# A change to a kernel

A Trainium2 kernel in Tile for eight cores. Each change is traced through the code before it is run; then its result is given, and at the end why.

## The inputs

From the reference program:

~~~python
D_MODEL = 2048
BATCH = 1
SEQ = 256
DEPTH = 1
HEAD_DIM = 64
Q_CHUNK = 128
A_CONFIGS = ((128, 1), (512, 4), (2048, 16))
N_A_GROUPS = len(A_CONFIGS)
A_HEADS_PER_GROUP = 4
A_HEADS = N_A_GROUPS * A_HEADS_PER_GROUP
A_BLOCK = 128
B_HEADS = 8
MOBA_BLOCK = 256
MOBA_TOPK = 3
C_KV_HEADS = 3
C_GROUP = 4
C_HEADS = C_KV_HEADS * C_GROUP
CMP_STRIDE = 16
CMP_LEN = 2 * CMP_STRIDE
CMP_HIDDEN = 128
SLC_BLOCK = 64
SLC_TOPN = 16
WIN = 512
FORCE_SCORE = 1e9
N_HEADS = A_HEADS + B_HEADS + C_HEADS
MIX_WIDTH = N_HEADS * HEAD_DIM
A_WIDTH = 3 * A_HEADS * HEAD_DIM
B_WIDTH = 3 * B_HEADS * HEAD_DIM
C_Q_WIDTH = C_HEADS * HEAD_DIM
C_KV_WIDTH = 6 * C_KV_HEADS * HEAD_DIM
C_GATE_WIDTH = 3 * C_HEADS
IN_WIDTH = A_WIDTH + B_WIDTH + C_Q_WIDTH + C_KV_WIDTH + C_GATE_WIDTH
D_FF = 5632
CONV_WIDTH = 3
N_BUCKETS = 32
T5_MAX_DIST = 2048
EPS = 1e-6
NEG = -1e30
Q_SCALE = HEAD_DIM ** -0.5
kernel_name = "hybrid_dilated_moba_nsa_convffn"
_drawn_inputs = setup_float32
def setup_float32(seed: int = 0) -> dict:
    key = jax.random.key(0)
    ks = jax.random.split(key, 14)
    nrm = jax.random.normal
    f32 = jnp.float32
    return {
        "x": nrm(ks[0], (BATCH, SEQ, D_MODEL), f32),
        "rel_table": 0.5 * nrm(ks[1], (N_HEADS, N_BUCKETS), f32),
        "w_in": nrm(ks[2], (DEPTH, D_MODEL, IN_WIDTH), f32) * D_MODEL ** -0.5,
        "w_out": nrm(ks[3], (DEPTH, MIX_WIDTH, D_MODEL), f32) * MIX_WIDTH ** -0.5,
        "cmp_w1": nrm(ks[4], (DEPTH, 2, CMP_LEN * HEAD_DIM, CMP_HIDDEN), f32) * (CMP_LEN * HEAD_DIM) ** -0.5,
        "cmp_w2": nrm(ks[5], (DEPTH, 2, CMP_HIDDEN, HEAD_DIM), f32) * CMP_HIDDEN ** -0.5,
        "cmp_pe": 0.5 * nrm(ks[6], (DEPTH, 2, CMP_LEN, HEAD_DIM), f32),
        "norm_attn": 1.0 + 0.05 * nrm(ks[7], (DEPTH, D_MODEL), f32),
        "norm_mlp": 1.0 + 0.05 * nrm(ks[8], (DEPTH, D_MODEL), f32),
        "w_up": nrm(ks[9], (DEPTH, D_MODEL, 2 * D_FF), f32) * D_MODEL ** -0.5,
        "conv_w": nrm(ks[10], (DEPTH, CONV_WIDTH, 2 * D_FF), f32) * CONV_WIDTH ** -0.5,
        "conv_b": 0.02 * nrm(ks[11], (DEPTH, 2 * D_FF), f32),
        "w_down": nrm(ks[12], (DEPTH, D_FF, D_MODEL), f32) * D_FF ** -0.5,
        "norm_final": 1.0 + 0.05 * nrm(ks[13], (D_MODEL,), f32),
    }
def setup_float32(seed=0):
    import zlib
    import numpy as np
    out = dict(_drawn_inputs(seed))
    spreads = {}
    factors = {'norm_attn': 3.355, 'conv_b': 3.863, 'norm_mlp': 3.653}
    for name, (base, spread) in spreads.items():
        noise = np.random.default_rng([zlib.crc32(name.encode()), seed]).standard_normal(out[name].shape)
        drawn = base * np.exp(spread * noise) if base else spread * noise
        out[name] = __import__('jax').numpy.asarray(drawn.astype(out[name].dtype))
    for name, factor in factors.items():
        out[name] = (out[name] * factor).astype(out[name].dtype)
    return out
def setup_inputs():
    return {k: jnp.asarray(v).astype(jnp.bfloat16) for k, v in setup_float32(0).items()}
~~~

## The kernel

This version passes the check below. Parts that the changes do not touch are left out, as marked.

~~~python
import math
import numpy as np
from concourse import bass, mybir
from concourse.expressions import smax
F32 = mybir.dt.float32
BF = mybir.dt.bfloat16
I32 = mybir.dt.int32
AF = mybir.ActivationFunctionType
ALU = mybir.AluOpType
AX = mybir.AxisListType
GROUP = [list(range(8))]
MANUAL = {mybir.EngineType.SP, mybir.EngineType.Pool}
ALL8 = ("core_a", "core_b", "hbm")
EPS = 1e-6
NEG = -1e30
def input_shard_spec():
    return {
        "rel_table": (ALL8, None),
        "w_out": (None, None, ALL8),
        "w_down": (None, ALL8, None),
        "norm_mlp": (None, ALL8),
    }
def _bucket(d):
    n = np.maximum(d, 0)
    nf = np.maximum(n, 1).astype(np.float32)
    large = 16 + (np.log(nf / np.float32(16)) / np.float32(math.log(128.0)) * 16).astype(np.int32)
    return np.where(n < 16, n, np.minimum(large, 31))
def _consts():
    d = np.arange(384) - 127
    onehot = np.zeros((8, 33, 384), np.float32)
    bk = _bucket(d)
    for p in range(8):
        onehot[p, bk, np.arange(384)] = 1.0
        ok = d >= 0
        if p == 0:
            ok = ok & (d <= 128)
        elif p == 1:
            ok = ok & (d % 4 == 0)
        elif p == 2:
            ok = ok & (d % 16 == 0)
        onehot[p, 32] = np.where(ok, 0.0, NEG)
# ... lines 42 to 54 stand in the diff
        c = 1.0 if p >= 5 else 0.0
        a = 1.0 if p < 3 else 0.0
        flags[p] = [c, 1 - c, 0.5 * c, 0.5 * c, 0.5 * c + 1 - c, 0.5 * c, a, 1 - a]
        offs[p, 14:16] = [c, 1 - c]
        if p < 5:
            q, k, v = (768 * p, 768 * p + 256, 768 * p + 512) if p < 3 else tuple(
                b + 256 * (p - 3) for b in (2304, 2816, 3328))
            offs[p, :3] = [q, k, v]
        else:
            g = p - 5
            kv = [4608 + 192 * i + 64 * g for i in range(6)]
            offs[p, 0] = 3840 + 256 * g
            offs[p, 3:10] = [kv[2], kv[4], kv[0], kv[1], kv[3], kv[5], 5708 + 12 * g]
    m = np.arange(128)
    E = ((m[:, None, None] % 16 == m[None, None, :] // 8) & (m[None, None, :] % 8 == np.arange(8)[None, :, None])).astype(np.float32)
    import ml_dtypes
    b16 = ml_dtypes.bfloat16
    return onehot.astype(b16), bf.astype(b16), f32c, flags, offs, E.reshape(128, 1024).astype(b16)
def kernel(tc, ins, outs):
    nc = tc.nc
    onehot_np, bf_np, f32_np, flags_np, offs_np, E_np = _consts()
    onehot_d = nc.inline_tensor(onehot_np, "c_onehot")
    bf_d = nc.inline_tensor(bf_np, "c_bf")
    f32_d = nc.inline_tensor(f32_np, "c_f32")
    flags_d = nc.inline_tensor(flags_np, "c_flags")
    offs_d = nc.inline_tensor(offs_np, "c_offs")
    E_d = nc.inline_tensor(E_np, "c_E")
    out = outs[0]
    x = ins["x"]
    pid = nc.partition_id()
    sb = tc.sbuf_pool(name="sbuf", bufs=1)
    wk = tc.sbuf_pool(name="work", bufs=3)
    pp = tc.psum_pool(name="ps", bufs=6)
    po = tc.psum_pool(name="po", bufs=1)
    with sb as S, wk as W, pp as P, po as PO, tc.manual_schedule(engines=MANUAL):
        def bank():
            return P.tile([128, 512], F32, name="bank")
        def obank(i):
            return PO.tile([128, 512], F32, name="ob%d" % i)
        last = [None]
        def tc_last():
# ... lines 96 to 109 stand in the diff
        wv = S.tile([128, 16, 256], BF, name="wv")
        w1 = S.tile([128, 2, 16, 128], BF, name="w1")
        xv = x[0].rearrange("(q p) c -> p q c", p=128)
# ... lines 113 to 121 stand in the diff
            nc.scalar.dma_start(out=relT[0:32, :], in_=ins["rel_table"][:, :].rearrange("h b -> b h"))
        nc.scalar.dma_start(out=oh[:], in_=onehot_d[bass.ds(pid, 1), :, :].rearrange("a p f -> (a p) f"))
        nc.scalar.dma_start(out=cf[:], in_=f32_d[:, :])
        nc.scalar.dma_start(out=flg[:], in_=flags_d[bass.ds(pid, 1), :, :].rearrange("a p f -> (a p) f"))
        eye = cbf[:, 0:128]
# ... lines 127 to 133 stand in the diff
        p = nc.sync.partition_id()
        over = smax(p - 3, 0)
        notA, isC = (p + 5) // 8, (p + 3) // 8
        isAB = 1 - isC
        lin = p * 768 - over * 512
        o_q = off(lin + isC * 1024, 256)
        for kq in range(2):
            nc.sync.dma_start(out=wq[:, 8 * kq:8 * kq + 8, :], in_=w_in[:, 8 * kq:8 * kq + 8, bass.ds(o_q, 256)])
        o_k, o_v = off(lin + 256 + notA * 256, 256), off(lin + 512 + notA * 512, 256)
        nc.sync.dma_start(out=wkk[:], in_=w_in[:, :, bass.ds(o_k, 256)], cond=isAB)
        nc.sync.dma_start(out=wv[:], in_=w_in[:, :, bass.ds(o_v, 256)], cond=isAB)
        kvg = smax(p - 5, 0)
        kv0 = kvg * 64 + 4608
        def slot(dst, s, o):
            nc.sync.dma_start(out=dst[:, :, 64 * s:64 * s + 64], in_=w_in[:, :, bass.ds(off(o, 64), 64)], cond=isC)
        for s, i in enumerate((2, 4, 0, 1)):
            slot(wkk, s, kv0 + 192 * i)
# ... lines 151 to 183 stand in the diff
        Et = S.tile([128, 8, 128], BF, name="Et")
        SYNC = mybir.DependencyInfo(mybir.DependencyClass.Sync, mybir.DependencyReason.DATA)
        def after(dma, ins_):
            if ins_ is not None:
                tc.add_manual_dep(dma.ins, ins_.ins.name, SYNC, reason="prefetch behind the exchange")
# ... lines 189 to 195 stand in the diff
                nc.sync.dma_start(out=wd[:, 0:5, cs], in_=ins["w_down"][0, 0:640, cs].rearrange("(k p) c -> p k c", p=128))
                if nb == 0:
# ... lines 198 to 207 stand in the diff
        onesb = S.tile([128, 8], BF, name="onesb")
        mhalf = S.tile([128, 2], F32, name="mhalf")
# ... lines 210 to 226 stand in the diff
            t = S.tile([128, n], F32, name=name)
            nc.vector.tensor_copy(t[:], v[:, 0:n])
            return t
        g1 = rows_T(rows1, 16, "g1")
        pv = obank(1)
        nc.tensor.matmul(pv[0:4, 0:384], lhsT=relT[:], rhs=oh[:], start=True, stop=True)
        vec = S.tile([4, 384], BF, name="vec")
        nc.vector.tensor_copy(vec[:], pv[0:4, 0:384])
        H = S.tile([128, 4, 256], BF, name="H")
        vap = vec[:]
        for h in range(4):
            src = vec[h:h + 1, :]
            nc.scalar.dma_start(out=H[:, h, :], in_=bass.AP(src.tensor, src.offset, [list(src.ap[0]), [1, 128], [1, 256]]))
        xT = S.tile([128, 16, 256], BF, name="xT")
        ssp = S.tile([128, 2, 2], F32, name="ssp")
        jk = S.tile([128, 2, 1024], BF, name="sqjunk")
        for kb in range(4):
            pt = bank()
            v = pt[:].bitcast(BF).rearrange("p (k t) -> p k t", k=4)
            for k in range(4):
                for q in range(2):
                    nc.tensor.transpose(v[:, k, 128 * q:128 * q + 128], x_t[:, q, 128 * (4 * kb + k):128 * (4 * kb + k) + 128], eye)
            for k in range(4):
                kt = 4 * kb + k
                if k % 2:
                    nc.vector.tensor_scalar(xT[:, kt, :], v[:, k, :], g1[:, kt:kt + 1], None, op0=ALU.mult)
                else:
                    nc.scalar.activation(xT[:, kt, :], v[:, k, :], AF.Copy, scale=g1[:, kt:kt + 1])
            if kb % 2:
                hf = kb // 2
                sl = slice(1024 * hf, 1024 * hf + 1024)
                nc.scalar.activation(jk[:, 0], x_t[:, 0, sl], AF.Square, accum_out=ssp[:, 0, hf:hf + 1])
                nc.vector.tensor_tensor_reduce(jk[:, 1], x_t[:, 1, sl], x_t[:, 1, sl], 1.0, 0.0, ALU.mult, ALU.add, ssp[:, 1, hf:hf + 1])
        def rstd_of(ssq, name, n=2):
            t = S.tile([128, n], F32, name=name + "_m")
            nc.vector.tensor_scalar(t[:], ssq, 1.0 / 2048, EPS, op0=ALU.mult, op1=ALU.add)
            r = S.tile([128, n], F32, name=name)
            nc.gpsimd.tensor_tensor(r[:], t[:], mhalf[:, 0:n], op=ALU.pow)
            return r
        def bcast_rows(r, pb, name):
            for q in range(2):
                dg = W.tile([128, 128], F32, name="diagf")
                nc.vector.tensor_scalar(dg[:], eyef, r[:, q:q + 1], None, op0=ALU.mult)
                mm(pb[:, 128 * q:128 * q + 128], onesf[:], dg[:], True, True)
            t = S.tile([128, 256], F32, name=name)
            nc.scalar.activation(t[:], pb[:, 0:256], AF.Copy)
            return t
        ssq1 = S.tile([128, 2], F32, name="ssq1")
        nc.vector.tensor_tensor(ssq1[:], ssp[:, :, 0], ssp[:, :, 1], op=ALU.add)
        rstd1 = rstd_of(ssq1[:], "rstd1")
        pq = [bank(), bank()]
        for kq in range(2):
            for m in range(2):
                for kt in range(8 * kq, 8 * kq + 8):
                    mm(pq[m][:, 0:256], wq[:, kt, 128 * m:128 * m + 128], xT[:, kt, :], kt == 0, kt == 15)
        rbc1 = bcast_rows(rstd1, obank(0), "rbc1")
        for m in range(2):
            for hh in range(2):
                ps_ = slice(64 * hh, 64 * hh + 64)
# ... lines 286 to 295 stand in the diff
                mm(pb[:, 0:256], wkk[:, kt, 128 * m:128 * m + 128], xT[:, kt, :], kt == 0, kt == 15)
            return pb
        T0 = S.tile([128, 256], BF, name="T0")
        T1 = S.tile([128, 256], BF, name="T1")
        K1 = S.tile([128, 2, 256], BF, name="K1")
        K2 = S.tile([128, 256], BF, name="K2")
        T0s = S.tile([128, 256], BF, name="T0s")
        pb = projT(0)
        nc.vector.tensor_tensor(T0[:], pb[:, 0:256], rbc1[:], op=ALU.mult)
        nc.scalar.activation(T0s[0:64, :], T0[0:64, :], AF.Copy, scale=flg[0:64, 0:1])
        nc.scalar.activation(T0s[64:128, :], T0[0:64, :], AF.Copy, scale=flg[0:64, 0:1])
# ... lines 307 to 312 stand in the diff
        Pall = S.tile([128, 8, 384], BF, name="Pall")
        def phaseA(br, h):
            kk = K1[:, h // 2, :] if br == 0 else K2[:]
            sp = bank()
            mm(sp[:, 128:384], qz[:, h, 128:256], kk, True)
            mm(sp[:, 0:128], qz[:, h, 0:128], kk[:, 0:128], False)
            mm(sp[:, 0:128], H[:, h, 0:128], anti, False, True)
            mm(sp[:, 256:384], H[:, h, 0:128], anti, False)
            mm(sp[:, 128:256], H[:, h, 128:256], anti, False, True)
            nm, dn = (stats[:, 0], stats[:, 1]) if br == 0 else (st2[:, 0], st2[:, 1])
            for q, sl in ((0, slice(0, 128)), (1, slice(128, 384))):
                nc.vector.reduce_max(nm[:, q, h:h + 1], sp[:, sl], axis=AX.X, negate=True)
                nc.scalar.activation(Pall[:, 4 * br + h, sl], sp[:, sl], AF.Exp, bias=nm[:, q, h:h + 1], accum_out=dn[:, q, h:h + 1])
        ev_s = S.tile([128, 8, 16], F32, name="ev_s")
        ev1 = [S.tile([128, 8, 256], BF, name="ev1_%d" % i) for i in range(2)]
        with tc.collective(replica_groups=GROUP, shared_outs=[ev_s[:], ev1[0][:], ev1[1][:]], sems=3) as cc:
            sm = cc.sems
            phaseA(0, 0)
            phaseA(0, 1)
            phaseA(1, 0)
            phaseA(1, 1)
            pb = projT(1)
            nc.vector.tensor_tensor(T1[:], pb[:, 0:256], rbc1[:], op=ALU.mult)
            nc.vector.scalar_tensor_tensor(K1[:, 1, :], in0=T1[:], scalar=flg[:, 1:2], in1=T0s[:], op0=ALU.mult, op1=ALU.add)
            phaseA(0, 2)
            phaseA(0, 3)
            cc.remote_dma_broadcast_einops(ev_s[:], sst[:], remote_sem=sm[0], repeat="R p f -> S p R f")
            nc.vector.tensor_copy(kc2[0:64, 0, :], T1[0:64, :])
            nc.vector.tensor_copy(kc2[64:128, 0, 0:255], T1[0:64, 1:256])
            nc.vector.tensor_copy(kc2[0:64, 1, :], T1[64:128, :])
            nc.vector.tensor_copy(kc2[64:128, 1, 0:255], T1[64:128, 1:256])
            gate = S.tile([128, 2, 4, 3], F32, name="gate")
            pvb = [obank(0), obank(1)]
# ... lines 346 to 381 stand in the diff
            nc.vector.tensor_tensor(nM[:], nM[:], ev_s[:, 2, 0:8], op=ALU.min)
            za = S.tile([128, 4, 8], F32, name="za")
            nc.vector.tensor_tensor(za[:, 0:3], ev_s[:, 0:3, 0:8], nM[:].unsqueeze(1).broadcast_to([128, 3, 8]), op=ALU.subtract)
            nc.vector.tensor_tensor(za[:, 3], sst[:, 0:8], nM[:], op=ALU.subtract)
            nc.vector.tensor_scalar(za[:, 3], za[:, 3], 0.0, None, op0=ALU.max)
# ... lines 387 to 461 stand in the diff
                nc.tensor.transpose(cv[:, 128 * q:128 * q + 128], pcn[:, 4 * q:4 * q + 4, :].rearrange("p h n -> p (h n)"), eye)
            pcT = S.tile([128, 256], BF, name="pcT")
            nc.vector.tensor_copy(pcT[:], cv[:, 0:256])
            pays = [S.tile([128, 256], BF, name="pay%d" % i) for i in range(2)]
            for pr in range(2):
                o_ = bank()
                n = 0
# ... lines 469 to 486 stand in the diff
            sm = cc.sems
            ob = [bank(), bank()]
            for m in range(2):
                for q in range(2):
                    mm(ob[m][:, 128 * q:128 * q + 128], xs[:, q, 128 * m:128 * m + 128], eye, q == 0)
            for pr in range(2):
                for m in range(2):
                    for s in range(8):
                        mm(ob[m][:, 0:256], wo[:, 2 * s + pr, 128 * m:128 * m + 128], ev1[pr][:, s, :], False, s == 7 and pr == 1)
                    if pr == 0:
                        g_ins = tc_last()
# ... lines 498 to 504 stand in the diff
            sp2 = obank(0)
            for q in range(2):
                for m in range(2):
# ... lines 508 to 513 stand in the diff
            cc.wait_inc(sm[2], 16, acquire=[ev_q[:]])
        x2r = S.tile([128, 2, 256], BF, name="x2r")
        xb = obank(1)
        xbv = xb[:].bitcast(BF)[:, 0:512].rearrange("p (q f) -> p q f", q=2)
        for q in range(2):
# ... lines 519 to 535 stand in the diff
            nc.vector.tensor_reduce(ssq2[:], ev_q[:].rearrange("p s q -> p q s"), op=ALU.add, axis=AX.X)
            rb2.append(rstd_of(ssq2[:], "rstd2"))
# ... lines 538 to 544 stand in the diff
                        mm(ub_ps[b][:, 256 * j:256 * j + 256], wu_l(2 * s, b, j), ev2[0][:, s, :], j == 0 and s == 0)
# ... lines 546 to 556 stand in the diff
                for s in range(8):
                    mm(ub_ps[b][:, 256 * j:256 * j + 256], wu_l(2 * s + 1, b, j), ev2[1][:, s, :], False, s == 7)
            ub = ubs[b % 3]
            nc.vector.tensor_tensor(ub[:, 0:nj, 2:258], ub_ps[b][:].rearrange("p (j t) -> p j t", j=2)[:, 0:nj], rb2[1][:].unsqueeze(1).broadcast_to([128, nj, 256]), op=ALU.mult)
            accs = []
            for j in range(nj):
                a_ = W.tile([128, 256], BF, name="acc%d" % j)
                c = [r2T[:, i:i + 1] for i in (cw_col(j if b < 5 else 2, t, b) for t in range(4))]
                nc.scalar.activation(a_[:], ub[:, j, 2:258], AF.Identity, scale=c[0], bias=c[3])
                nc.vector.scalar_tensor_tensor(a_[:], in0=ub[:, j, 1:257], scalar=c[1], in1=a_[:], op0=ALU.mult, op1=ALU.add)
                nc.vector.scalar_tensor_tensor(a_[:], in0=ub[:, j, 0:256], scalar=c[2], in1=a_[:], op0=ALU.mult, op1=ALU.add)
                accs.append(a_)
            sg = W.tile([128, 256], BF, name="sg")
            if b < 5:
                nc.scalar.activation(sg[:], accs[1][:], AF.Silu)
                nc.gpsimd.tensor_tensor(act[:, b, :], sg[:], accs[0][:], op=ALU.mult)
            else:
                nc.scalar.activation(sg[0:64, :], accs[0][64:128, :], AF.Silu)
                nc.vector.tensor_tensor(act[0:64, 5, :], sg[0:64, :], accs[0][0:64, :], op=ALU.mult)
        rsv = S.tile([128, 2, 8, 256], BF, name="wkk")
        rsx = S.tile([128, 512], BF, name="rsx")
        ev3 = [S.tile([128, 8, 256], BF, name="ev1_%d" % q) for q in range(2)]
        oap = out[0].rearrange("(q S t) (c f) -> q (t c) S f", q=2, S=8, c=8)
        with tc.collective(replica_groups=GROUP, shared_outs=[rsv[:], rsx[:], ev3[0][:], ev3[1][:]], sems=5) as cc:
# ... lines 581 to 583 left out
            def down(q, nb, pb, k0, k1):
                for kt in range(k0, k1):
                    mm(pb[:], act[:, kt, 128 * q:128 * q + 128], wd[:, kt, 512 * nb:512 * nb + 512], kt == 0, kt == 5)
            def piece(q, nb, pb):
                yp = W.tile([128, 512], BF, name="yp")
                if nb % 2:
                    nc.vector.tensor_copy(yp[:], pb[:])
                else:
                    nc.scalar.activation(yp[:], pb[:], AF.Copy)
                cc.remote_dma_broadcast_einops(rsv[:, q, 2 * nb:2 * nb + 2, :].rearrange("p c f -> p (c f)"), yp[:], remote_sem=sm[1 + q], rearrange="R (S t) g -> S (R t) g")
            fs = {}
            def reduce(q):
                cc.wait_inc(sm[1 + q], 64, acquire=[rsv[:, q]])
                f = obank(q)
                mm(f[:, 0:256], eye, rsx[:, 256 * q:256 * q + 256], True)
                for c in range(8):
                    mm(f[:, 0:256], Et[:, c, :], rsv[:, q, c, :], False, c == 7)
                fs[q] = f
                ss3 = S.tile([128, 1], F32, name="ss3_%d" % q)
                jk3 = W.tile([128, 256], BF, name="sg")
                nc.scalar.activation(jk3[:], f[:, 0:256], AF.Square, accum_out=ss3[:])
                nc.tensor.matmul(f[:, 256:257], lhsT=blkf, rhs=ss3[:], start=True, stop=True, skip_group_check=True)
            def final(q):
# ... lines 607 to 609 left out
                nc.vector.scalar_tensor_tensor(fin[:], in0=f[:, 0:256], scalar=rstd3[:, 0:1], in1=nf[:], op0=ALU.mult, op1=ALU.mult)
                cc.remote_dma_broadcast_einops(ev3[q][:], fin[:], remote_sem=sm[3 + q], repeat="R p f -> S p R f")
            pbs = [bank() for _ in range(4)]
# ... lines 613 to 617 left out
            for nb in range(4):
                pb = bank()
                down(1, nb, pb, 0, 6)
                piece(1, nb, pb)
# ... lines 622 to 630 left out
~~~

## The check

Each version is built for the chip and then run in the instruction-level simulator with its race detector on. The run must end, and the outputs must be finite and agree with the reference within bounds. A version can fail by a data race, a semaphore race, a deadlock, NaN or inf, wrong values, a read of memory that it has not written, or a refusal by the build. The simulator fills memory that was never written with NaN and refuses most reads of bytes that still belong to an earlier tile. Tile gives a tile its slot at its first write; tiles of one tag take their slots in the order in which the code first writes them, while other ready work may be reordered; a deadlock over slots is found when the kernel is built.

## Change 1, to the kernel above

~~~diff
--- before.py
+++ after.py
@@ -42,13 +42,15 @@
         onehot[p, :32, ~ok] = 0.0
     eye = np.eye(128, dtype=np.float32)
     bf = np.concatenate([eye, eye[::-1]], 1)
-    cm = np.full((128, 2, 32), NEG, np.float32)
+    cm = np.full((128, 2, 4, 32), NEG, np.float32)
+    cm[:, :, :, 15] = -1e29
     for t in range(256):
         for n in range(15):
             if 16 * n + 31 <= t:
-                cm[t % 128, t // 128, n] = 0.0
+                cm[t % 128, t // 128, :, n] = 0.0
+    bf = np.concatenate([bf, cm.reshape(128, 256)], 1)
     blk = (np.arange(128)[:, None] // 8 == np.arange(128)[None, :] // 8).astype(np.float32)
-    f32c = np.concatenate([eye, blk, cm.reshape(128, 64)], 1)
+    f32c = np.concatenate([eye, blk], 1)
     flags = np.zeros((8, 128, 8), np.float32)
     offs = np.zeros((8, 16), np.int32)
     for p in range(8):
@@ -96,14 +98,18 @@
             return last[0]
         def mm(o_, l_, r_, st_, sp_=False):
             last[0] = nc.tensor.matmul(o_, lhsT=l_, rhs=r_, start=st_, stop=sp_, skip_group_check=True)
+        def warm(n):
+            pb = obank(0)
+            for _ in range(n):
+                nc.tensor.matmul(pb[:, 0:256], lhsT=xT[:, 0, 0:128], rhs=xT[:, 1, :], start=True, stop=True, skip_group_check=True)
         x_t = S.tile([128, 2, 2048], BF, name="x_t")
-        cbf = S.tile([128, 256], BF, name="cbf")
-        cf = S.tile([128, 320], F32, name="cf")
+        cbf = S.tile([128, 512], BF, name="cbf")
+        cf = S.tile([128, 256], F32, name="cf")
         flg = S.tile([128, 8], F32, name="flg")
         oh = S.tile([33, 384], BF, name="oh")
         relT = S.tile([33, 4], BF, name="relT")
         rows1 = S.tile([128, 128], BF, name="rows1")
-        rows2 = S.tile([128, 128], BF, name="rows2")
+        rows2 = S.tile([46, 128], BF, name="rows2")
         rowsp = S.tile([128, 128], BF, name="rowsp")
         wq = S.tile([128, 16, 256], BF, name="wq")
         wkk = S.tile([128, 16, 256], BF, name="wkk")
@@ -113,9 +119,7 @@
         nc.scalar.dma_start(out=rows1[0:16, :], in_=ins["norm_attn"][0, :].rearrange("(a b) -> a b", b=128))
         nc.scalar.dma_start(out=cbf[:], in_=bf_d[:, :])
         nc.vector.memset(relT[32:33, :], 1.0)
-        nc.vector.memset(rows2[:], 0.0)
         nc.vector.memset(wv[:, :, 192:256], 0.0)
-        nc.vector.memset(w1[:], 0.0)
         for c4 in range(4):
             nc.sync.dma_start(out=x_t[:, :, 512 * c4:512 * c4 + 512], in_=xv[:, :, 512 * c4:512 * c4 + 512])
         with nc.allow_non_contiguous_dma(reason="tiny table"):
@@ -127,7 +131,6 @@
         anti = cbf[:, 128:256]
         eyef = cf[:, 0:128]
         blkf = cf[:, 128:256]
-        cmask = cf[:, 256:320].rearrange("p (q n) -> p q n", q=2)
         w_in = ins["w_in"][0].rearrange("(k p) c -> p k c", p=128)
         def off(v, n):
             return nc.s_assert_within(v, 0, 5796 - n, skip_runtime_bounds_check_because="linear in the core index")
@@ -151,33 +154,32 @@
         slot(wv, 2, kvg * 12 + 5708)
         for i in range(2):
             for k in range(2):
-                nc.sync.dma_start(out=w1[:, i, 8 * k:8 * k + 8], in_=ins["cmp_w1"][0, i].rearrange("(i p) h -> p i h", p=128)[:, 8 * k:8 * k + 8, bass.ds(p * 0, 128)], cond=isC)
+                nc.sync.dma_start(out=w1[:, i, 8 * k:8 * k + 8], in_=ins["cmp_w1"][0, i].rearrange("(i p) h -> p i h", p=128)[:, 8 * k:8 * k + 8, :])
         slot(wv, 0, kv0 + 192 * 3)
         slot(wv, 1, kv0 + 192 * 5)
         w2 = S.tile([128, 3, 64], BF, name="w2")
         nc.gpsimd.dma_start(out=rowsp[0:32, :], in_=ins["cmp_pe"][0].rearrange("a (i l) e -> (a i) (l e)", l=2))
         for i, j in enumerate((0, 0, 1)):
             nc.gpsimd.dma_start(out=w2[:, i], in_=ins["cmp_w2"][0, j])
-        gp = pid
-        nc.gpsimd.dma_start(out=rows2[32:34, :], in_=ins["norm_mlp"][0, :].rearrange("(a b) -> a b", b=128))
+        nc.gpsimd.dma_start(out=rows2[0:2, :], in_=ins["norm_mlp"][0, :].rearrange("(a b) -> a b", b=128))
         cw, cb = ins["conv_w"], ins["conv_b"]
-        for base, off in ((34, 0), (54, 5632)):
+        for base, off_ in ((2, 0), (22, 5632)):
             for j in range(4):
                 src = cw[0, j:j + 1] if j < 3 else cb[0:1]
-                nc.gpsimd.dma_start(
-                    out=rows2[base + 5 * j:base + 5 * j + 5, :],
-                    in_=src[:, bass.ds(gp * 704 + off, 640)].rearrange("o (r c) -> (o r) c", c=128))
-            half = 0 if off == 0 else 64
-            nc.gpsimd.dma_start(out=rows2[74:77, half:half + 64], in_=cw[0, :, bass.ds(gp * 704 + off + 640, 64)])
-            nc.gpsimd.dma_start(out=rows2[77:78, half:half + 64], in_=cb[0:1, bass.ds(gp * 704 + off + 640, 64)])
-        nf = S.tile([128, 256], BF, name="nf")
-        nfs = ins["norm_final"][:]
-        nc.gpsimd.dma_start(out=nf[:], in_=bass.AP(nfs.tensor, nfs.offset, [[0, 16], [256, 8], [1, 256]]))
+                nc.gpsimd.dma_start(out=rows2[base + 5 * j:base + 5 * j + 5, :],
+                                    in_=src[:, bass.ds(pid * 704 + off_, 640)].rearrange("o (r c) -> (o r) c", c=128))
+            half = 0 if off_ == 0 else 64
+            nc.gpsimd.dma_start(out=rows2[42:45, half:half + 64], in_=cw[0, :, bass.ds(pid * 704 + off_ + 640, 64)])
+            nc.gpsimd.dma_start(out=rows2[45:46, half:half + 64], in_=cb[0:1, bass.ds(pid * 704 + off_ + 640, 64)])
         wo = S.tile([128, 16, 256], BF, name="wo")
         nc.sync.dma_start(out=wo[:], in_=ins["w_out"][0].rearrange("(k p) c -> p k c", p=128))
         xs = S.tile([128, 2, 256], BF, name="xs")
         nc.sync.dma_start(out=xs[:], in_=x[0, :, bass.ds(pid * 256, 256)].rearrange("(q p) c -> p q c", p=128))
-        wu = S.tile([128, 16, 1408], BF, name="wu")
+        nf = S.tile([128, 256], BF, name="nf")
+        nfs = ins["norm_final"][:]
+        nc.sync.dma_start(out=nf[:], in_=bass.AP(nfs.tensor, nfs.offset, [[0, 16], [256, 8], [1, 256]]))
+        wu = S.tile([128, 16, 1280], BF, name="wu")
+        wmix = S.tile([128, 16, 2, 64], BF, name="wmix")
         w_up = ins["w_up"][0].rearrange("(s m p) c -> p m s c", p=128, m=2)
         wuv = wu[:].rearrange("p (s m) c -> p m s c", m=2)
         wd = S.tile([128, 6, 2048], BF, name="wd")
@@ -189,7 +191,9 @@
         def load_wu(n, gate_=None):
             m, sg, j = n // 8, n % 8 // 2, n % 2
             ss = slice(2 * sg, 2 * sg + 2)
-            after(nc.sync.dma_start(out=wuv[:, m, ss, 704 * j:704 * j + 704], in_=w_up[:, m, ss, bass.ds(pid * 704 + 5632 * j, 704)]), gate_)
+            after(nc.sync.dma_start(out=wuv[:, m, ss, 640 * j:640 * j + 640], in_=w_up[:, m, ss, bass.ds(pid * 704 + 5632 * j, 640)]), gate_)
+        def load_mix(j):
+            nc.sync.dma_start(out=wmix[:, :, j, :], in_=ins["w_up"][0].rearrange("(k p) c -> p k c", p=128)[:, :, bass.ds(pid * 704 + 5632 * j + 640, 64)])
         def load_wd():
             for nb in range(4):
                 cs = slice(512 * nb, 512 * nb + 512)
@@ -198,10 +202,12 @@
                     nc.sync.dma_start(out=wd[0:64, 5, :], in_=ins["w_down"][0, 640:704])
             nc.sync.dma_start(out=Et[:], in_=E_d[:, :].rearrange("p (c m) -> p c m", c=8))
         qz = S.tile([128, 4, 256], BF, name="qz")
-        vz = [[S.tile([128, 4, 128], BF, name="vz%d%d" % (br, st)) for st in range(2)] for br in range(2)]
+        vz1 = [S.tile([128, 4, 128], BF, name="vz1%d" % st) for st in range(2)]
+        vz2 = [S.tile([128, 2, 128], BF, name="vz2%d" % st) for st in range(2)]
+        gv4 = S.tile([128, 4, 32], BF, name="gv4")
+        gk = S.tile([128, 32], BF, name="gk")
         kc2 = S.tile([128, 2, 256], BF, name="kc2")
         vcb = S.tile([128, 2, 128], BF, name="vcb")
-        gh = S.tile([128, 2, 32], BF, name="gh")
         act = S.tile([128, 6, 256], BF, name="act")
         ubs = [S.tile([128, 2, 258], BF, name="ub%d" % i) for i in range(3)]
         onesf = S.tile([128, 128], F32, name="onesf")
@@ -210,17 +216,13 @@
         nc.vector.memset(onesf[:], 1.0)
         nc.vector.memset(mhalf[:], -0.5)
         nc.vector.memset(qz[:], 0.0)
-        for r_ in vz:
-            for t_ in r_:
+        def late_memsets():
+            for t_ in (kc2, vcb, gv4, gk, vz1[0], vz1[1], vz2[0], vz2[1]):
                 nc.vector.memset(t_[:], 0.0)
-        nc.vector.memset(onesb[:], 1.0)
-        nc.vector.memset(kc2[:], 0.0)
-        nc.vector.memset(vcb[:], 0.0)
-        nc.vector.memset(gh[:], 0.0)
-        nc.vector.memset(act[64:128, 5, :], 0.0)
-        for u in ubs:
-            nc.vector.memset(u[:, :, 0:2], 0.0)
-        nc.gpsimd.memset(wd[64:128, 5, :], 0.0)
+            nc.vector.memset(onesb[:], 1.0)
+            nc.vector.memset(act[64:128, 5, :], 0.0)
+            for u in ubs:
+                nc.vector.memset(u[:, :, 0:2], 0.0)
         def rows_T(rows, n, name, bk=None):
             v = (bk or obank(0))[:].bitcast(BF)[:, 0:128]
             nc.tensor.transpose(v[:, 0:n], rows[0:n, :], eye[0:n, 0:n])
@@ -286,10 +288,6 @@
                 nc.vector.scalar_tensor_tensor(qz[ps_, 2 * m + hh, :], in0=pq[m][ps_, 0:256], scalar=0.125, in1=rbc1[ps_, :], op0=ALU.mult, op1=ALU.mult)
         hr1 = S.tile([128, 2], F32, name="hr1")
         nc.gpsimd.tensor_scalar(hr1[:], rstd1[:], 0.5, None, op0=ALU.mult)
-        rn1 = S.tile([128, 2], F32, name="rn1")
-        nc.gpsimd.tensor_scalar(rn1[:], rstd1[:], flg[:, 1:2], None, op0=ALU.mult)
-        rs1 = S.tile([128, 2], F32, name="rs1")
-        nc.gpsimd.tensor_scalar(rs1[:], rstd1[:], flg[:, 0:1], None, op0=ALU.mult)
         def projT(m):
             pb = bank()
             for kt in range(16):
@@ -307,6 +305,7 @@
         nc.vector.scalar_tensor_tensor(K1[:, 0, :], in0=T0[:], scalar=flg[:, 1:2], in1=T0s[:], op0=ALU.mult, op1=ALU.add)
         nc.vector.tensor_copy(K2[0:64, :], T0[64:128, :])
         nc.vector.tensor_copy(K2[64:128, :], T0[64:128, :])
+        late_memsets()
         sst = S.tile([128, 16], F32, name="sst")
         stats = sst[:].rearrange("p (s q h) -> p s q h", s=2, q=2)
         st2 = S.tile([128, 2, 2, 4], F32, name="st2")
@@ -346,36 +345,77 @@
             for st in range(2):
                 for kt in range(16):
                     mm(pvb[st][:, 128:256], xT[:, kt, 128 * st:128 * st + 128], wv[:, kt, 128:256], kt == 0, kt == 15)
-            phaseA(1, 2)
-            phaseA(1, 3)
+            V4 = [S.tile([128, 256], BF, name="V4%d" % st) for st in range(2)]
             for st in range(2):
                 th = W.tile([128, 12], F32, name="th")
                 nc.scalar.activation(th[:], pvb[st][:, 180:192], AF.Tanh, scale=hr1[:, st:st + 1])
                 nc.vector.scalar_tensor_tensor(
                     gate[:, st], in0=th[:].rearrange("p (h b) -> p h b", h=4), scalar=flg[:, 2:3],
                     in1=flg[:, 3:6].unsqueeze(1).broadcast_to([128, 4, 3]), op0=ALU.mult, op1=ALU.add)
+            phaseA(1, 2)
+            phaseA(1, 3)
             r2a = rows_T(rowsp, 32, "r2a", bank())
             kcp = S.tile([128, 2, 16, 16], BF, name="kcp")
             for i in range(2):
                 base = kc2[:, i, :]
                 src = bass.AP(base.tensor, base.offset, [list(base.ap[0]), [2, 16], [16, 15]])
                 nc.vector.tensor_tensor(kcp[:, i, :, 0:15], src, r2a[:, 16 * i:16 * i + 16].unsqueeze(2).broadcast_to([128, 16, 15]), op=ALU.add)
-            gdb = S.tile([128, 2, 2, 4], F32, name="gdb")
-            nc.vector.reciprocal(gdb[:, 1], st2[:, 1])
-            nc.vector.tensor_tensor(gdb[:, 1], gdb[:, 1], gate[:, :, :, 2], op=ALU.mult)
+            gdb = [S.tile([128, 2, 4], F32, name="gdb%d" % i) for i in range(2)]
+            nc.vector.reciprocal(gdb[1][:], st2[:, 1])
+            nc.vector.tensor_tensor(gdb[1][:], gdb[1][:], gate[:, :, :, 2], op=ALU.mult)
             PTall = S.tile([128, 2, 2048], BF, name="x_t")[:].rearrange("p a b -> p (a b)")[:, 0:3072].rearrange("p (u c) -> p u c", u=8)
-            def phaseB1(br, h):
+            def phaseB1(br, h, eng):
                 D = W.tile([128, 2, 128], BF, name="D")
                 for q in range(2):
-                    nc.vector.tensor_scalar(D[:, q], eye, gdb[:, br, q, h:h + 1], None, op0=ALU.mult)
+                    (nc.gpsimd if br == 1 and q else nc.vector).tensor_scalar(D[:, q], eye, gdb[br][:, q, h:h + 1], None, op0=ALU.mult)
                 tp = bank()
                 for b in range(3):
                     mm(tp[:, 128 * b:128 * b + 128], Pall[:, 4 * br + h, 128 * b:128 * b + 128], D[:, min(b, 1)], b == 0, True)
-                if h % 2:
+                if eng == 0:
                     return nc.vector.tensor_copy(PTall[:, 4 * br + h], tp[:, 0:384])
                 return nc.scalar.activation(PTall[:, 4 * br + h], tp[:, 0:384], AF.Copy)
+            hp = bank()
+            for i in range(2):
+                for j in range(16):
+                    mm(hp[:, 16 * i:16 * i + 15], w1[:, i, j, :], kcp[:, i, j, 0:15], j == 0, j == 15)
+            hv = hp[:, 0:32].rearrange("p (i n) -> p i n", i=2)[:, :, 0:15]
+            hsq = S.tile([128, 2, 15], F32, name="hsq")
+            nc.scalar.activation(hsq[:], hv, AF.Square)
+            nc.vector.tensor_scalar(hsq[:], hsq[:], 0.044715, 1.0, op0=ALU.mult, op1=ALU.add)
+            nc.vector.tensor_tensor(hsq[:], hv, hsq[:], op=ALU.mult)
+            hth = S.tile([128, 2, 15], F32, name="hth")
+            nc.scalar.activation(hth[:], hsq[:], AF.Tanh, scale=0.7978845608028654)
+            nc.vector.scalar_tensor_tensor(gk[:, 0:15], in0=hth[:, 0], scalar=1.0, in1=hv[:, 0], op0=ALU.add, op1=ALU.mult)
+            nc.vector.scalar_tensor_tensor(gv4[:, :, 0:15], in0=hth[:, 1].unsqueeze(1).broadcast_to([128, 4, 15]), scalar=1.0,
+                                           in1=hv[:, 1].unsqueeze(1).broadcast_to([128, 4, 15]), op0=ALU.add, op1=ALU.mult)
+            kp = bank()
+            mm(kp[:, 0:32], w2[:, 0:2, :].rearrange("p a e -> p (a e)"), gk[:], True, True)
+            mm(kp[:, 64:128], gv4[:].rearrange("p a e -> p (a e)"), w2[:, 2, :], True, True)
+            kc = S.tile([128, 32], BF, name="kc")
+            nc.vector.tensor_scalar(kc[:], kp[:, 0:32], 0.5, None, op0=ALU.mult)
+            sc = bank()
+            mm(sc[:, 0:256], eye, cbf[:, 256:512], True)
+            for q in range(2):
+                for h in range(4):
+                    o_ = 128 * q + 32 * h
+                    mm(sc[:, o_:o_ + 32], qz[:, h, 128 * q:128 * q + 128], kc[:], False, True)
             for h in range(4):
-                phaseB1(1, h)
+                nc.scalar.activation(vcb[32 * h:32 * h + 32, h // 2, 64 * (h % 2):64 * (h % 2) + 64], kp[32 * h:32 * h + 32, 64:128], AF.Copy, scale=0.5)
+            scv = sc[:, 0:256].rearrange("p (g n) -> p g n", n=32)
+            mc = S.tile([128, 8], F32, name="mc")
+            nc.vector.tensor_reduce(mc[:], scv, op=ALU.max, axis=AX.X)
+            pc = S.tile([128, 8, 32], F32, name="pc")
+            nc.vector.tensor_tensor(pc[:], scv, mc[:].unsqueeze(2).broadcast_to([128, 8, 32]), op=ALU.subtract)
+            nc.scalar.activation(pc[:], pc[:], AF.Exp)
+            dc = S.tile([128, 8], F32, name="dc")
+            nc.vector.tensor_reduce(dc[:], pc[:], op=ALU.add, axis=AX.X)
+            nc.vector.reciprocal(dc[:], dc[:])
+            dcv = dc[:].rearrange("p (q h) -> p q h", q=2)
+            nc.vector.tensor_tensor(dcv, dcv, gate[:, :, :, 0], op=ALU.mult)
+            pcn = S.tile([128, 8, 32], BF, name="pcn")
+            nc.vector.tensor_tensor(pcn[:], pc[:], dc[:].unsqueeze(2).broadcast_to([128, 8, 32]), op=ALU.mult)
+            for h in range(4):
+                phaseB1(1, h, 1)
             cc.wait_inc(sm[0], 16, acquire=[ev_s[:]])
             nM = S.tile([128, 8], F32, name="nM")
             nc.vector.tensor_tensor(nM[:], ev_s[:, 0, 0:8], ev_s[:, 1, 0:8], op=ALU.min)
@@ -387,75 +427,29 @@
             nc.scalar.activation(za[:], za[:], AF.Exp, scale=-1.0)
             nc.vector.tensor_tensor(za[:, 0:3], za[:, 0:3], ev_s[:, 0:3, 8:16], op=ALU.mult)
             zs = S.tile([128, 8], F32, name="zs")
-            nc.vector.tensor_tensor(zs[:], za[:, 0], za[:, 1], op=ALU.add)
-            nc.vector.tensor_tensor(zs[:], zs[:], za[:, 2], op=ALU.add)
+            nc.vector.tensor_reduce(zs[:], za[:, 0:3].rearrange("p g n -> p n g"), op=ALU.add, axis=AX.X)
             nc.vector.reciprocal(zs[:], zs[:])
             nc.vector.scalar_tensor_tensor(za[:, 3], in0=za[:, 3], scalar=flg[:, 6:7], in1=zs[:], op0=ALU.mult, op1=ALU.mult)
-            nc.vector.reciprocal(gdb[:, 0], stats[:, 1])
-            nc.vector.scalar_tensor_tensor(gdb[:, 0], in0=gdb[:, 0], scalar=flg[:, 7:8], in1=gate[:, :, :, 1], op0=ALU.mult, op1=ALU.mult)
-            nc.vector.tensor_tensor(gdb[:, 0], gdb[:, 0], za[:, 3].rearrange("p (q h) -> p q h", q=2), op=ALU.add)
+            nc.vector.reciprocal(gdb[0][:], stats[:, 1])
+            nc.vector.scalar_tensor_tensor(gdb[0][:], in0=gdb[0][:], scalar=flg[:, 7:8], in1=gate[:, :, :, 1], op0=ALU.mult, op1=ALU.mult)
+            nc.vector.tensor_tensor(gdb[0][:], gdb[0][:], za[:, 3].rearrange("p (q h) -> p q h", q=2), op=ALU.add)
             for h in range(4):
-                g_ins = phaseB1(0, h)
+                g_ins = phaseB1(0, h, h % 2)
                 load_wu(h, g_ins if h % 2 == 0 else None)
-            hp = bank()
-            for i in range(2):
-                for j in range(16):
-                    mm(hp[:, 16 * i:16 * i + 15], w1[:, i, j, :], kcp[:, i, j, 0:15], j == 0, j == 15)
-            hs = S.tile([128, 2, 15], F32, name="hs")
-            hv = hp[:, 0:32].rearrange("p (i n) -> p i n", i=2)[:, :, 0:15]
-            nc.vector.tensor_copy(hs[:], hv)
-            hsq = S.tile([128, 2, 15], F32, name="hsq")
-            nc.vector.tensor_tensor(hsq[:], hs[:], hs[:], op=ALU.mult)
-            nc.vector.tensor_scalar(hsq[:], hsq[:], 0.044715, 1.0, op0=ALU.mult, op1=ALU.add)
-            nc.vector.tensor_tensor(hsq[:], hsq[:], hs[:], op=ALU.mult)
-            hth = S.tile([128, 2, 15], F32, name="hth")
-            nc.scalar.activation(hth[:], hsq[:], AF.Tanh, scale=0.7978845608028654)
-            nc.vector.tensor_scalar(hth[:], hth[:], 0.5, 0.5, op0=ALU.mult, op1=ALU.add)
-            nc.vector.tensor_tensor(gh[:, :, 0:15], hth[:], hs[:], op=ALU.mult)
-            gv4 = S.tile([128, 4, 32], BF, name="gv4")
-            nc.vector.tensor_copy(gv4[:], gh[:, 1, :].unsqueeze(1).broadcast_to([128, 4, 32]))
-            kp = bank()
-            mm(kp[:, 0:32], w2[:, 0:2, :].rearrange("p a e -> p (a e)"), gh[:, 0, :], True, True)
-            mm(kp[:, 64:128], gv4[:].rearrange("p a e -> p (a e)"), w2[:, 2, :], True, True)
-            kc = S.tile([128, 32], BF, name="kc")
-            nc.vector.tensor_copy(kc[:], kp[:, 0:32])
-            for h in range(4):
-                nc.scalar.activation(vcb[32 * h:32 * h + 32, h // 2, 64 * (h % 2):64 * (h % 2) + 64], kp[32 * h:32 * h + 32, 64:128], AF.Copy)
-            sc = bank()
-            for q in range(2):
-                for h in range(4):
-                    o_ = 128 * q + 32 * h
-                    mm(sc[:, o_:o_ + 32], qz[:, h, 128 * q:128 * q + 128], kc[:], True, True)
             for st in range(2):
                 for kt in range(16):
                     mm(pvb[st][:, 0:128], xT[:, kt, 128 * st:128 * st + 128], wv[:, kt, 0:128], kt == 0, kt == 15)
-            scs = S.tile([128, 2, 4, 32], F32, name="scs")
-            scv = sc[:, 0:256].rearrange("p (q h n) -> p q h n", q=2, h=4)
-            for q in range(2):
-                nc.vector.tensor_tensor(scs[:, q], scv[:, q], cmask[:, q].unsqueeze(1).broadcast_to([128, 4, 32]), op=ALU.add)
-            mc = S.tile([128, 8], F32, name="mc")
-            scf = scs[:].rearrange("p q h n -> p (q h) n")
-            nc.vector.tensor_reduce(mc[:], scf, op=ALU.max, axis=AX.X)
-            nc.vector.tensor_scalar(mc[:], mc[:], -1e29, None, op0=ALU.max)
-            nc.vector.tensor_tensor(scf, scf, mc[:].unsqueeze(2).broadcast_to([128, 8, 32]), op=ALU.subtract)
-            pc = S.tile([128, 8, 32], F32, name="pc")
-            nc.scalar.activation(pc[:], scf, AF.Exp)
-            dc = S.tile([128, 8], F32, name="dc")
-            nc.vector.tensor_reduce(dc[:], pc[:], op=ALU.add, axis=AX.X)
-            nc.vector.tensor_scalar(dc[:], dc[:], 1e-30, None, op0=ALU.max)
-            nc.vector.reciprocal(dc[:], dc[:])
-            dcv = dc[:].rearrange("p (q h) -> p q h", q=2)
-            nc.vector.tensor_tensor(dcv, dcv, gate[:, :, :, 0], op=ALU.mult)
-            pcn = S.tile([128, 8, 32], BF, name="pcn")
-            nc.vector.tensor_tensor(pcn[:], pc[:], dc[:].unsqueeze(2).broadcast_to([128, 8, 32]), op=ALU.mult)
-            for st in range(2):
-                pb = pvb[st]
+                nc.scalar.activation(V4[st][:], pvb[st][:, 0:256], AF.Copy, scale=rstd1[:, st:st + 1])
                 v0 = W.tile([128, 64], BF, name="v0")
-                nc.scalar.activation(v0[:], pb[:, 0:64], AF.Copy, scale=rs1[:, st:st + 1])
-                for h in range(4):
-                    c = 64 * (h % 2)
-                    nc.vector.scalar_tensor_tensor(vz[0][st][:, h, c:c + 64], in0=pb[:, 64 * h:64 * h + 64], scalar=rn1[:, st:st + 1], in1=v0[:], op0=ALU.mult, op1=ALU.add)
-                    nc.scalar.activation(vz[1][st][:, h, c:c + 64], pb[:, 64:128], AF.Copy, scale=rstd1[:, st:st + 1])
+                nc.vector.tensor_scalar(v0[:], V4[st][:, 0:64], flg[:, 0:1], None, op0=ALU.mult)
+                for par in range(2):
+                    o1 = vz1[st][:, par, 64 * par:64 * par + 64]
+                    nc.vector.scalar_tensor_tensor(bass.AP(o1.tensor, o1.offset, [list(o1.ap[0]), [256, 2], [1, 64]]),
+                                                   in0=V4[st][:].rearrange("p (a b e) -> p b a e", a=2, b=2)[:, par], scalar=flg[:, 1:2],
+                                                   in1=v0[:].unsqueeze(1).broadcast_to([128, 2, 64]), op0=ALU.mult, op1=ALU.add)
+                o2 = vz2[st][:, 0, :]
+                nc.gpsimd.tensor_copy(bass.AP(o2.tensor, o2.offset, [list(o2.ap[0]), [192, 2], [1, 64]]),
+                                      V4[st][:, 64:128].unsqueeze(1).broadcast_to([128, 2, 64]))
             ct = bank()
             cv = ct[:].bitcast(BF)
             for q in range(2):
@@ -469,18 +463,19 @@
                 for h in (2 * pr, 2 * pr + 1):
                     for br in (1, 0):
                         u = 4 * br + h
-                        mm(o_[:, 0:256], vz[br][0][:, h, :], PTall[:, u, 0:256], n == 0)
-                        mm(o_[:, 128:256], vz[br][1][:, h, :], PTall[:, u, 256:384], False)
+                        vzz = [vz2[st][:, h % 2, :] if br else vz1[st][:, h, :] for st in range(2)]
+                        mm(o_[:, 0:256], vzz[0], PTall[:, u, 0:256], n == 0)
+                        mm(o_[:, 128:256], vzz[1], PTall[:, u, 256:384], False)
                         n += 1
                 mm(o_[:, 0:256], vcb[:, pr, :], pcT[:], False, True)
                 nc.scalar.activation(pays[pr][:], o_[:, 0:256], AF.Copy)
                 cc.remote_dma_broadcast_einops(ev1[pr][:], pays[pr][:], remote_sem=sm[1 + pr], repeat="R p f -> S p R f")
-            w_ag1 = []
+            warm(24)
             for pr in range(2):
                 cc.wait_inc(sm[1 + pr], 16, acquire=[ev1[pr][:]])
         ev2 = [S.tile([128, 8, 256], BF, name="ev2_%d" % i) for i in range(2)]
         ev_q = S.tile([128, 8, 2], F32, name="ev_q")
-        r2T = rows_T(rows2, 78, "r2T")
+        r2T = rows_T(rows2, 46, "r2T")
         x2T = S.tile([128, 2, 256], BF, name="x2T")
         sq2 = S.tile([128, 2, 256], BF, name="sq2")
         with tc.collective(replica_groups=GROUP, shared_outs=[ev_q[:], ev2[0][:], ev2[1][:]], sems=3) as cc:
@@ -498,7 +493,7 @@
                         load_wu(4 + m, g_ins)
             for m in range(2):
                 p2 = S.tile([128, 256], BF, name="p2_%d" % m)
-                nc.vector.tensor_scalar(p2[:], ob[m][:, 0:256], r2T[:, 32 + m:33 + m], None, op0=ALU.mult)
+                nc.vector.tensor_scalar(p2[:], ob[m][:, 0:256], r2T[:, m:m + 1], None, op0=ALU.mult)
                 cc.remote_dma_broadcast_einops(ev2[m][:], p2[:], remote_sem=sm[m], repeat="R p f -> S p R f")
                 nc.scalar.activation(sq2[:, m], ob[m][:, 0:256], AF.Square)
                 nc.vector.tensor_copy(x2T[:, m], ob[m][:, 0:256])
@@ -508,6 +503,7 @@
                     mm(sp2[:, 8 * q:8 * q + 8], sq2[:, m, 128 * q:128 * q + 128], onesb[:], m == 0, m == 1)
             pq2 = S.tile([128, 2], F32, name="pq2")
             nc.vector.tensor_copy(pq2[:], sp2[:, 0:16].rearrange("p (q o) -> p q o", q=2)[:, :, 0])
+            warm(22)
             cc.remote_dma_broadcast_einops(ev_q[:], pq2[:], remote_sem=sm[2], repeat="R p f -> S p R f")
             cc.wait_inc(sm[0], 16, acquire=[ev2[0][:]])
             cc.wait_inc(sm[1], 16, acquire=[ev2[1][:]])
@@ -519,17 +515,12 @@
             for m in range(2):
                 nc.tensor.transpose(xbv[:, q, 128 * m:128 * m + 128], x2T[:, m, 128 * q:128 * q + 128], eye)
         nc.scalar.activation(x2r[:], xbv, AF.Copy)
-        cw_col = lambda kind, j, i: (34 + 5 * j + i) if kind == 0 else ((54 + 5 * j + i) if kind == 1 else 74 + j)
+        nc.gpsimd.memset(wd[64:128, 5, :], 0.0)
+        cw_col = lambda kind, j, i: (2 + 5 * j + i) if kind == 0 else ((22 + 5 * j + i) if kind == 1 else 42 + j)
         def wu_l(kt, b, j):
             if b == 5:
                 return wmix[:, kt, :, :].rearrange("p j c -> p (j c)")
-            return wu[:, kt, 704 * j + 128 * b:704 * j + 128 * b + 128]
-        wmix = S.tile([128, 2, 1024], BF, name="sqjunk")[:].rearrange("p a (k j c) -> p (a k) j c", j=2, c=64)
-        wmv = wmix.rearrange("p (s m) j c -> p m j s c", m=2)
-        def mix_copy(m, sg):
-            ss = slice(2 * sg, 2 * sg + 2)
-            for j in range(2):
-                nc.scalar.activation(wmv[:, m, j, ss], wuv[:, m, ss, 704 * j + 640:704 * j + 704], AF.Copy)
+            return wu[:, kt, 640 * j + 128 * b:640 * j + 128 * b + 128]
         rb2 = []
         def rstd2_bc():
             ssq2 = S.tile([128, 2], F32, name="ssq2")
@@ -538,7 +529,6 @@
             rb2.append(bcast_rows(rb2[0], obank(0), "rbc2"))
         ub_ps = [bank() for _ in range(6)]
         for sg in range(4):
-            mix_copy(0, sg)
             for b in range(6):
                 for j in range(2 if b < 5 else 1):
                     for s in (2 * sg, 2 * sg + 1):
@@ -546,11 +536,12 @@
                 if sg == 0 and b == 0:
                     for n in range(6, 16):
                         load_wu(n, tc_last() if n == 6 else None)
+                        if n == 6:
+                            load_mix(0)
+                            load_mix(1)
                     load_wd()
                 if sg == 0 and b == 2:
                     rstd2_bc()
-        for sg in range(4):
-            mix_copy(1, sg)
         for b in range(6):
             nj = 2 if b < 5 else 1
             for j in range(nj):
~~~

### Trace

1. The hunks, in order.
   - `_consts`: the mask grows to [128,2,4,32], gets column 15 = -1e29, and moves from `f32c` into `bf`.
   - `warm(n)`: matmuls into `obank(0)` reading `xT`. `cbf` becomes 512 wide, `cf` 256, `rows2` [46,128].
   - The memsets of `rows2` and `w1`, and `cmask`, go.
   - `w1` loads unconditionally; `rows2` is renumbered; `off` becomes `off_`; `nf` moves to the sync queue.
   - `wu` is 1280 wide; `wmix` is its own tile, filled by `load_mix`.
   - `vz` splits into `vz1` and `vz2`; `gh` is replaced by `gk` and `gv4`; memsets go to `late_memsets`.
   - `rn1` and `rs1` go. `V4`, split `gdb`, and a `phaseB1` with engine choice come in. The compressed branch moves earlier.
   - `zs` by reduce; new `vz` fills; two `warm` calls; new `r2T` indices; `wd` memset moved; `mix_copy` dropped.

2. Mask layout. `bf` is eye, anti (256 columns) and 2·4·32 = 256 mask columns: 512, matching `cbf`. `f32c` is 128+128 = 256, matching `cf`, and `blkf = cf[:, 128:256]` still fits. Mask column for (q,h,n) is 128q+32h+n, the same as `o_ = 128 * q + 32 * h`. The axes agree.

3. Does the mask in PSUM accumulate correctly? `mm(sc[:, 0:256], eye, cbf[:, 256:512], True)` starts over 256 columns and all 128 partitions; the Trainium skill's PSUM page says a first matmul clears the bits of the bank and sets those it writes, and later ones without it add. The eight following calls pass False, so they add. 0·(-1e30) is a zero, so no NaN. Closed.

4. Fully masked rows, t < 31. Old code clamped the maximum to -1e29. Now column 15 carries -1e29: `gk` column 15 is zero from the memset, so its `kc` column and score are 0. The maximum is -1e29, column 15 gives exp(0)=1, others exp(-9e29)=0, `dc` = 1. Then `pcn` column 15 equals the gate, but `vcb` row 32h+15 comes from `gv4` column 15, which is zero. Contribution 0, as before. For t=255, n=14 needs 16·14+31=255, allowed; column 15 underflows to 0. Good.

5. GELU halves. `gk` and `gv4` hold (tanh+1)·h without the 0.5; `kc` multiplies by 0.5 and the `vcb` copy has `scale=0.5`. Both consumers are covered. Each vector instruction here has at most one PSUM input (`hv` or `kp`), within the PSUM page's limit of one.

6. Non-C cores now have real `w1` instead of zeros. Can that leak? `gate[...,0]` there is 0.5c·th + 0.5c = 0 exactly, so `pcn` is 0 as long as values stay finite. `kc2` is a projected key of modest size, and tanh saturates. `pcn` is 0 times finite: no leak. All of `w1` is written by four DMAs, i=0,1 and k=0,1, each 8 of 16 rows.

7. `rows2` without its memset: 0:2 norm; base 2 covers 2..21 (j=0 gives 2..6, j=3 gives 17..21); base 22 covers 22..41; 42:45 and 45:46 are written in halves 0 and 64. All 46×128 are written, and `rows_T(rows2, 46, ...)` reads exactly those. `cw_col`: 2+5j+i, 22+5j+i, 42+j, so kind 2 with j=3 is row 45, the bias. `r2T[:, m:m + 1]` is norm row m. Consistent.

8. `wmix`: source column pid·704+5632j+640, 64 wide; last core, j=1: 4928+5632+640+64 = 11264 = 2·5632, in range. Row k·128+p equals kt=2s+m in `wu`. `wu_l` for b=5 flattens j then c, so up sits in 0:64 and gate in 64:128, as `accs[0][64:128]` expects. Both `load_mix` calls precede block 5's matmuls of sg 0 in the text? They are issued at sg=0, b=0; block 5 follows. For b ≤ 4, 640j+128b+128 ends at 1280. In bounds.

9. `vz1` fill. For par=1: start head 1, column 64 (192 elements), step 256 reaches head 3, column 64 (448). `in0` rearranged (a b e) at b=1 gives heads 1 and 3. With par=0, heads 0 and 2. Result V4·(1-c)+V4[:,0:64]·c with `rstd1` already applied: the old formula. `vz2`: elements 0..63 and 192..255, that is parity 0 columns 0:64 and parity 1 columns 64:128; the use is `vz2[st][:, h % 2, :]`. The remaining halves are zero from `late_memsets`, which stands before these writes. GpSimd reads `V4`, SBUF, not PSUM. Legal.

10. Other moved memsets. `kc2`, whose column 255 of the lower half stays zero, is cleared before the T1 copies; `vcb` before its copies; `onesb` before `sp2`; `act[64:128,5]` and `ubs[..., 0:2]` before the MLP. The `wd[64:128, 5, :]` memset stands before `load_wd` and `down`, which read all 128 rows. Tile orders each by bytes.

11. `V4` reads `pvb[st][:, 0:256]`: columns 128:256 came from an earlier group; the later group on 0:128 has a first matmul that clears bits, not data. The values remain.

12. `warm`: does `obank(0)` clash? The first call follows the `V4` reads of `pvb[0]`, and `r2T` takes ob0 after it. The second follows `pq2`'s read of `sp2`, and `rb2`'s `bcast_rows` comes after. Each predecessor's readers do not wait on the warm matmuls, so no slot cycle. `xT[:, 0..1]` is written long before, and no visible tile reuses that tag. `warm` does not touch `last`, so the gates hold real matmuls.

13. Order on the manual Pool queue. `D[:, 1]` for branch 1 is written by GpSimd before `cc.wait_inc(sm[0], ...)` in the text, and depends on `st2` and `gate`, not on `ev_s`. The fourth `D` (three slots) waits for the first's matmul, which needs only Pall and D. The `vz2` copies need `V4`, which no send awaits. No cycle across cores appears. `nf` on SP stands before any gated load.

14. Banks: `hp`, `kp`, `sc` are each read out by vector or scalar without waiting on a later bank; at most three live beside the `tp` tiles. Six suffice.

15. Space: `vz` -1024, `V4` +1024, `wu` -4096, `wmix` +4096, `cbf` +512, `cf` -256, `scs` -1024: it shrinks.

16. `reciprocal(zs)` after the strided reduce of three groups of eight has the same operands as the two adds. `gdb` tiles [128,2,4] match `gate[:, :, :, b]`.

17. Weighing: no fault found. The riskiest new access is the hand-built strided write into `vz1`/`vz2`; the offsets 192→448 and 0→192 with zeroed gaps close it. Lines left out could only matter if they used `gp` or `w_ag1`, and nothing printed does. The forecast is a pass.

Verdict before the run: it passes the check (chance of passing: 85 in 100).

### Result

The version passed the check.

## Why change 1 passed

A near version read memory that it had not written, or went out of bounds:

~~~text
concourse.bass_interp.WorkerFailure: Worker process crashed during simulation: 1 (exit code 1), 2 (exit code 1), 3 (exit code 1), 4 (exit code 1), 5 (exit code 1), 6 (exit code 1), 7 (exit code 1), 8 (exit code 1)
Worker 1 raised ValueError: rows2_122: access pattern [[640, 3], [1, 640]] at element offset 256, with 2-byte elements, spans bytes [0, 1280) of each partition, counted from the tensor's first byte there, but the tensor's bytes there are [0, 256). On trn2 a run past the end does not wrap into the next partition: it lands on whatever is allocated after the tensor in the same one. Keep the access inside the tensor, or allocate one tensor that covers the whole range
[cut]
~~~

From that version to this one:

~~~diff
--- before.py
+++ after.py
@@ -165,7 +165,8 @@
         cw, cb = ins["conv_w"], ins["conv_b"]
         for base, off_ in ((2, 0), (22, 5632)):
-            nc.gpsimd.dma_start(out=rows2[base:base + 15, :].rearrange("(j r) c -> j r c", r=5),
-                                in_=cw[0, :, bass.ds(pid * 704 + off_, 640)].rearrange("j (r c) -> j r c", c=128))
-            nc.gpsimd.dma_start(out=rows2[base + 15:base + 20, :], in_=cb[0, bass.ds(pid * 704 + off_, 640)].rearrange("(r c) -> r c", c=128))
+            for j in range(4):
+                src = cw[0, j:j + 1] if j < 3 else cb[0:1]
+                nc.gpsimd.dma_start(out=rows2[base + 5 * j:base + 5 * j + 5, :],
+                                    in_=src[:, bass.ds(pid * 704 + off_, 640)].rearrange("o (r c) -> (o r) c", c=128))
             half = 0 if off_ == 0 else 64
             nc.gpsimd.dma_start(out=rows2[42:45, half:half + 64], in_=cw[0, :, bass.ds(pid * 704 + off_ + 640, 64)])
~~~

The easiest place to break was the loading of `rows2`, which this change renumbers and which no longer has a memset behind it. Five rows per tap must land on five partitions of a [46,128] tile.

The passing version keeps `for j in range(4)` with `out=rows2[base + 5 * j:base + 5 * j + 5, :]`. That destination is a plain partition slice: dim 0 steps one row and each row holds 128 elements. The splitting is done on the DRAM side, by `rearrange("o (r c) -> (o r) c", c=128)`.

The near version folded the taps into one DMA on `rows2[base:base + 15, :].rearrange("(j r) c -> j r c", r=5)`. The message prints its pattern as [[640, 3], [1, 640]] at element offset 256. That offset is 2·128, so it is the first trip, base 2; 640 is 5·128. Only the outer dim can select partitions, so the run of 640 two-byte elements covers 1280 bytes in a partition where the tile has 256.

The rule comes from the message, and the DMA and SBUF pages agree: later dims move along the same partition and do not wrap.

The slices also cover every row that is read: 2 to 21, 22 to 41, then 42:46 in two halves, after the norm in 0:2.

The trace in hindsight. Step 7 decided the part the near run tests: it counted every row of `rows2`, though it did not ask how the destination pattern chooses partitions. Step 17 ranked the `vz1` and `vz2` writes as riskiest; the near run failed at `rows2`. Its claim that left-out lines matter only through `gp` or `w_ag1` is too narrow, since the change also removes `rn1`, `rs1`, `cmask` and other names; the pass shows that no left-out line needs them.

Step 13 is false in "`V4`, which no send awaits". The sends read `pays[pr]`, copied from `o_`, whose matmuls use `vz1` and `vz2`, both filled from `V4`. What holds is that `V4` is computed from this core's own `xT`, `wv` and `rstd1`, with no operand that a peer sends. Its finding of no cycle stands.

The pass settles, for the simulator, the doubts over the mask accumulation, `warm` on `obank(0)`, the bank count and the moved memsets. Behaviour on a chip: not run.

When DMAs into an SBUF tile are renumbered or merged, check that each destination reaches its partitions through dim 0, and that each later run stays inside the tile's row, as well as counting the rows.
